# A change to a kernel

A Trainium2 kernel in raw Bass. Each change is traced through the code before it is run; then its result is given, and at the end why.

## The inputs

From the reference program:

~~~python
D_MODEL = 1024
BATCH = 1
SEQ = 512
DEPTH = 2
CHUNK = 64
EPS = 1e-6
HEAD_DIM = 64
ATTN_WIDTH = D_MODEL // 2
ATTN_HEADS = ATTN_WIDTH // HEAD_DIM
ROPE_DIM = HEAD_DIM // 4
ROPE_THETA = 500000.0
IDX_HEADS = 4
IDX_DIM = 64
IDX_SCALE = (IDX_DIM ** -0.5) * (IDX_HEADS ** -0.5)
TOPK_MAX = 256
QBLOCK = 64
CONV_WIDTH = D_MODEL // 2
CONV_GROUPS = 8
CONV_K = 3
N_BRANCH = 2
MLP_HIDDEN = 4 * D_MODEL
PROJ_SIZES = (ATTN_WIDTH, ATTN_WIDTH, ATTN_WIDTH, IDX_HEADS * IDX_DIM, IDX_DIM, IDX_HEADS,
              CONV_WIDTH, CONV_WIDTH, CONV_WIDTH, N_BRANCH * D_MODEL)
IN_COLS = sum(PROJ_SIZES)
DEPTH_2 = 1
ATTN_WIDTH_2 = D_MODEL // 2
ATTN_HEAD_DIM = 64
N_ATTN_HEADS = ATTN_WIDTH_2 // ATTN_HEAD_DIM
MLSTM_WIDTH = D_MODEL - ATTN_WIDTH_2
N_MLSTM_HEADS = 4
MLSTM_HEAD_DIM = MLSTM_WIDTH // N_MLSTM_HEADS
MLSTM_CHUNK = 64
CONV_WIDTH_2 = 4
DILATED_PATTERNS = ((128, 1), (512, 4), (2048, 16))
ATTN_BLOCK = 128
ATTN_SCALE = ATTN_HEAD_DIM ** -0.5
N_MOD = 6
def setup_inputs(seed=0):
    out = dict(first_inputs(seed))
    for name, value in second_inputs(seed + 1).items():
        if name != "x":
            out[name + "_2"] = value
    return out
def setup_inputs(seed=0):
    import zlib
    import numpy as np
    out = dict(_drawn_inputs(seed))
    spreads = {}
    factors = {'g_mix_2': 5.21,
     'b_conv_2': 64.0,
     'b_igate_2': 64.0,
     'q_norm_g_2': 8.0,
     'k_norm_g_2': 8.0,
     'mlstm_norm_g_2': 22.047,
     'g_ffn_2': 11.193}
    for name, (base, spread) in spreads.items():
        noise = np.random.default_rng([zlib.crc32(name.encode()), seed]).standard_normal(out[name].shape)
        drawn = base * np.exp(spread * noise) if base else spread * noise
        out[name] = __import__('jax').numpy.asarray(drawn.astype(out[name].dtype))
    for name, factor in factors.items():
        out[name] = (out[name] * factor).astype(out[name].dtype)
    return out
~~~

## The kernel

This version passes the check below. Parts that the changes do not touch are left out, as marked.

~~~python
import numpy as np
from contextlib import ExitStack
import concourse.bass as bass
from concourse import mybir
F32 = mybir.dt.float32
F32R = mybir.dt.float32r
ALU = mybir.AluOpType
ACT = mybir.ActivationFunctionType
AX_X = mybir.AxisListType.X
P = 128
S = 512
D = 1024
KT = D // P
# ... lines 14 to 16 left out
TOPK = min(256, S // 4)
ATT = HEADS * HD
AT = ATT // P
TT = S // P
# ... lines 21 to 23 left out
FF_TILES = [8, 8, 6]
# ... lines 25 to 28 left out
BLK = 2048
ROW, FIRST_FREE = 4 * S, 16512
B_IQ, B_IK, B_Q, B_K, B_V, B_CONV, B_G1, B_YCONV, B_G0, B_YATT, B_MIX, B_MLP = 0, 1, 2, 4, 6, 8, 14, 18, 20, 24, 26, 30
LAYER_BLOCKS = B_MLP + 8 * CHUNKS
C_QA, C_KA, C_VA, C_IF, C_QM, C_KM, C_VM, C_OG, C_OUT, C_FF = 0, 2, 4, 6, 7, 9, 11, 13, 15, 19
HEAD2_SLOTS = [t for t in range(2 * C_IF, 2 * C_OUT) if t != 2 * C_IF + 1]
F_ROW = 32
SECOND_BLOCKS = C_FF + sum(n + 4 for n in FF_TILES)
# ... lines 37 to 39 left out
SECOND_BANKS += [(t - T_FF) % 4 for t in range(T_FF, T_FF + 2 * (SECOND_BLOCKS - C_FF))]
BANK_USES = [SECOND_BANKS[:t].count(b) for t, b in enumerate(SECOND_BANKS)]
BLOCKS = LAYERS * LAYER_BLOCKS + SECOND_BLOCKS
def first_tile(j):
    return 2 * j + 2 * min(max(j - B_YCONV, 0), 2) + 2 * min(max(j - B_YATT, 0), 2)
LAYER_TILES = first_tile(LAYER_BLOCKS)
# ... lines 46 to 66 left out
def nth(layer, per_layer, k, step=1):
    return layer * (per_layer * step) + k * step + step
def two_blocks(nc, weights, ada, c_rows, consts, rope, tri_bias, mult_bias, tri_mask, layer_params, params, x_in, selectors, out):
    with ExitStack() as ctx:
# ... lines 71 to 73 left out
        x = sb("x", [P, KT, S])
        a_hi = sb("a_hi", [P, KT, S], F32R)
        a_lo = sb("a_lo", [P, KT, S], F32R)
        w_raw = sb("w_raw", [P, 2, BLK])
        w_hi = sb("w_hi", [P, 2, BLK], F32R)
        w_lo = sb("w_lo", [P, 2, BLK], F32R)
        v = sb("v", [P, TT, ATT])
        y_hi = sb("y_hi", [P, AT, S], F32R)
        y_lo = sb("y_lo", [P, AT, S], F32R)
        g = sb("g", [P, KT, S])
        cs_rope = sb("cs_rope", [P, 2, S])
        mrows = sb("mrows", [F_ROW + MH, 2, S])
        kc = sb("kc", [P, K_N])
        rms = sb("rms", [P, S])
        mt = sb("mt", [P, S])
        one = ExitStack()
        q = sb("q", [P, AT, S], F32, one)
        k = sb("k", [P, AT, S], F32, one)
        iqk = sb("iqk", [P, 3, S], F32, one)
# ... lines 93 to 96 left out
        b_hi = sb("b_hi", [P, KT, S], F32R, two)
        b_lo = sb("b_lo", [P, KT, S], F32R, two)
        two.close()
        one.enter_context(nc.sbuf_tensor("region_1", [P, 2 * KT * S], F32))
        ctx.enter_context(one)
        yc_all = sb("yc", [P, KT * S + 2 * TT * MH])
# ... lines 103 to 106 left out
        mod = sb("mod", [P, 48])
# ... lines 108 to 121 left out
        ps = [ctx.enter_context(nc.psum_tensor(f"ps{b}", [P, S], F32)) for b in range(8)]
        def sem(name):
            return ctx.enter_context(nc.semaphore(name))
# ... lines 125 to 136 left out
        tile_done = sem("tile_done")
# ... lines 138 to 202 left out
        qn_ss = sem("qn_ss")
        qn_ms = sem("qn_ms")
        qn_root = sem("qn_root")
        qn_spread = sem("qn_spread")
        qn_turned = sem("qn_turned")
        qk_normed = sem("qk_normed")
        v2_ready = sem("v2_ready")
        mc_first = sem("mc_first")
        mc_ready = sem("mc_ready")
        mc_tanh = sem("mc_tanh")
        mc_silu = sem("mc_silu")
        mv_ready = sem("mv_ready")
        og_ready = sem("og_ready")
        row_hi = sem("row_hi")
        row_split = sem("row_split")
        f_ready = sem("f_ready")
        f_log = sem("f_log")
        m_rows = sem("m_rows")
        m_exp = sem("m_exp")
        a_turned = sem("a_turned")
        a_cols = sem("a_cols")
        m_bc = sem("m_bc")
        m_scores = sem("m_scores")
        m_gap = sem("m_gap")
        m_decay = sem("m_decay")
        m_probs = sem("m_probs")
        m_num = sem("m_num")
        m_sq = sem("m_sq")
        m_ms = sem("m_ms")
        m_root = sem("m_root")
        m_spread = sem("m_spread")
        m_turned = sem("m_turned")
        m_out = sem("m_out")
        m_hi = sem("m_hi")
# ... lines 237 to 242 stand in the diff
        def wcols(t, slot, deep, kt, c0, n):
            return t[:, slot, :].rearrange("p (k c) -> p k c", k=deep)[:, kt, c0:c0 + n]
        rot_m, ident, ones, half = (kc[:, c:c + P] for c in (K_ROT, K_ID, K_ONES, K_HALF))
        iq, ik = iqk[:, 0:2, :], iqk[:, 2:3, :]
        pr2 = iqk[:, :, :].rearrange("p a b -> p (a b)")[:, 0:TRI[TT]]
        probs, turned_probs = (pr, pr2), (pt, pr)
        acc = yc[:, KT - 1, :]
        shift_row = g[0:2, 2, 0:2 * P]
        nms, nroot, ntmp = g[:, 2, :], g[:, 3, :], g[:, 6, :]
        ada_w = v
        c_row, *ada_p = (yc[:, c:c + 2, :].rearrange("p a b -> p (a b)") for c in (0, 2, 4))
        mv_end = TT * MH * (P + 2)
        mv = yc_all[:, 0:mv_end].rearrange("p (t h c) -> p t h c", t=TT, h=MH)
        mq, mk = yc_all[:, mv_end:].rearrange("p (h t) -> p h t", h=MH), g[:, 0:4, :]
        og = [cs_rope[:, 0, :], mt[:, :], iq[:, 0, :], iq[:, 1, :]]
        tri = cs_rope[:, 1, 0:P]
        sel, iw_rows = mrows[:, 0, :], mrows[0:MH, 1, :]
        row_a, row_b, row_e, row_g = g[0:MH, 6, :], g[0:MH, 7, :], mrows[0:MH, 1, :], rms[0:MH, :]
        row_parts, sel_parts = (b_hi[0:F_ROW + MH, e, :] for e in range(2))
        key_bank = (ps[4][:, :], ps[5][:, 0:384], ps[6][:, 0:256], ps[5][:, 384:512])
        query_bank = (ps[5][:, 384:512], ps[6][:, 0:256], ps[5][:, 0:384], ps[4][:, :])
        def score_bank(i, e):
            return {3: ps[4 + e][:, :], 2: ps[4 + e][:, 0:384], 1: ps[6][:, 256 * e:256 * e + 256],
                    0: ps[4 + e][:, 384:512]}[i]
        gained_acc, gain_sq = yc[:, KT - 2, :], qcol[:, 2, 0:KT]
        m_bank, m_pr = (ps[3][:, :], ps[2][:, :], ps[7][:, :], ps[7][:, :]), (bias, pr)
        num_bank = [ps[b][:, 0:2 * (P + 2)].rearrange("p (t c) -> p t c", t=2) for b in (3, 2)]
        rope_tiles = [iq[:, 0, :], iq[:, 1, :], ik[:, 0, :], *(q[:, i, :] for i in range(AT)), *(k[:, i, :] for i in range(AT))]
        rope_group = [g[:, 4, :], g[:, 5, :], g[:, 6, :]]
        def rotary(r, e):
            group = [r < end for _, end in ROPE_GROUPS].index(True)
            at = ROTARY * (2 * (r - ROPE_GROUPS[group][0]) + e)
            return rope_tiles[r][HD * e:HD * e + ROTARY, :], rope_group[group][at:at + ROTARY, :]
        first_sq = [ps[b][:, :] for b in (3, 4, 5, 7)] * 2
        def f32(ap):
            return ap.bitcast(F32)
        @block.sync
        def _(sync):
            for e in range(4):
                piece = slice(e * BLK // 4, (e + 1) * BLK // 4)
                sync.dma_start(w_raw[:, 0, piece], weights[0][:, piece]
                               ).then_inc(w0_loaded[e] if e < 3 else w_loaded[0], 16)
                if e == 0:
                    for n in range(2):
                        sync.dma_start(x[:, n, :], x_in[n * P:(n + 1) * P]).then_inc((x_first, x_loaded[0])[n], 16)
                else:
                    sync.dma_start(x[:, 2 * e:2 * e + 2, :], x_in[2 * e * P:2 * (e + 1) * P].rearrange(
                        "(n p) t -> p n t", p=P)).then_inc(x_loaded[e], 16)
            sync.dma_start(w_raw[:, 1, :], weights[1]).then_inc(w_loaded[1], 16)
            for dst, src in ((kc[:, :], consts), (cs_rope[:, :, :], rope), (bias[:, 0:P], tri_bias)):
                sync.dma_start(dst, src).then_inc(setup_loaded, 16)
            with sync.Fori(1, BLOCKS // 2) as pair:
                for s in range(2):
                    sync.wait_ge(w_lo_ready, pair * 8 + 4 * (s - 1))
                    sync.dma_start(w_raw[:, s, :], weights[bass.ds(pair * 2 + s, 1)].rearrange("a p n -> p (a n)")
# ... lines 298 to 307 stand in the diff
                piece = slice(e * BLK // 4, (e + 1) * BLK // 4)
                nc.gpsimd.tensor_tensor(w_lo[:, s, piece], w_raw[:, s, piece], f32(w_hi[:, s, piece]), ALU.subtract
                                        ).then_inc(w_lo_ready, 1)
            for s in range(2):
                for e in range(4):
                    pool.wait_ge(first_hi, 4 * s + e + 1)
                    low_piece(s, e)
            def split(n, s):
                pool.wait_ge(w_hi_ready, n - 1)
                for e in range(4):
                    low_piece(s, e)
            with pool.Fori(1, BLOCKS // 2) as pair:
                for s in range(2):
                    split(pair * 2 + s, s)
            split(BLOCKS - 1, (BLOCKS - 1) % 2)
        @block.tensor
        def _(pe):
            def low_parts(L, first):
                waited = set()
                def low(kt, deep=KT):
                    part = kt * 4 // deep
                    if part not in waited:
                        waited.add(part)
                        pe.wait_ge(w_lo_ready, nth(L, 4 * LAYER_BLOCKS, first + part))
                return low
            def product(o, s, deep, depth, c0, m, hi, lo, low, tiles=1, between=None, at=5):
                for kt in range(depth):
                    low(kt, deep)
                    if between is not None and kt == at:
                        between()
                    wh, wl = wcols(w_hi, s, deep, kt, c0, m), wcols(w_lo, s, deep, kt, c0, m)
                    nc.tensor.matmul(o, wh, hi(kt), start=kt == 0, stop=False)
                    nc.tensor.matmul(o, wh, lo(kt), start=False, stop=False)
                    last = nc.tensor.matmul(o, wl, hi(kt), start=False, stop=kt == depth - 1)
                last.then_inc(tile_done, tiles)
            def tile(L, t, s, deep, c0, hi, lo, low, m=P, depth=None, uses=None, tiles=1, between=None, at=5):
                pe.wait_ge(bank_free[t % 4], nth(L, LAYER_TILES // 4, t // 4 if uses is None else uses))
                product(ps[t % 4][0:m, :], s, deep, depth or deep, c0, m,
                        lambda kt: hi[:, kt, :], lambda kt: lo[:, kt, :], low, tiles, between, at)
            def tile_pair(o, s, src, ready, low, depth=KT, deep=None):
                for kt in range(depth):
                    ready(kt)
                    low(kt, deep or depth)
                    for u in range(len(o)):
                        wh, wl = (wcols(w, s, deep or depth, kt, u * P, P) for w in (w_hi, w_lo))
                        nc.tensor.matmul(o[u], wh, src[0][:, kt, :], start=kt == 0, stop=False)
                        nc.tensor.matmul(o[u], wh, src[1][:, kt, :], start=False, stop=False)
                        last = nc.tensor.matmul(o[u], wl, src[0][:, kt, :], start=False, stop=kt == depth - 1)
                        if kt == depth - 1:
                            last.then_inc(tile_done, 1)
            def high_first(o, s, hi_ready, lo_ready, count, low):
                for kt in range(KT):
                    low(kt)
                    pe.wait_ge(hi_ready, count(kt))
                    parts = [[wcols(w, s, KT, kt, u * P, P) for w in (w_hi, w_lo)] for u in range(2)]
# ... lines 363 to 366 left out
                    for u in range(2):
                        last = nc.tensor.matmul(o[u], parts[u][0], a_lo[:, kt, :], start=False, stop=kt == KT - 1)
                        if kt == KT - 1:
                            last.then_inc(tile_done, 1)
            def token_tiles(L, t, s, tokens, half, low, uses):
                for tt in tokens:
# ... lines 373 to 375 left out
                    for kt in range(AT):
# ... lines 377 to 379 left out
                        wh, wl = (wcols(w, s, AT, kt, 0, 4 * P) for w in (w_hi, w_lo))
                        nc.tensor.matmul(ps[b][:, :], ah, wh, start=n == 0, stop=False)
                        nc.tensor.matmul(ps[b][:, :], ah, wl, start=False, stop=False)
                        last = nc.tensor.matmul(ps[b][:, :], al, wh, start=False, stop=n == KT - 1)
                    if half == 1:
                        last.then_inc(tile_done, 1)
                if half == 0 and tokens[-1] == TT - 1:
# ... lines 387 to 398 left out
            def scores(L, pair, part):
                if part == 1:
                    pe.wait_ge(masked, nth(L, TT * HEADS, 2 * TT * pair + 2))
                for i, e in SCORE_ORDER[part]:
                    rows = slice(HD * e, HD * e + HD)
# ... lines 404 to 425 left out
            def beside(L, s):
# ... lines 427 to 442 left out
                if LOGIT_SLOT <= s < LOGIT_SLOT + IDX_HEADS:
# ... lines 444 to 448 left out
                    for i, e in LOGIT_ORDER[part]:
                        rows = slice(HD * e, HD * e + HD)
# ... lines 451 to 468 left out
            for _ in range(WARM_UP):
                nc.tensor.matmul(ps[6][:, 0:2 * P], f32(b_hi[:, 0, 0:P]), f32(b_hi[:, 0, 0:2 * P]), start=True, stop=True)
            with pe.Fori(0, LAYERS) as L:
                for j in range(B_MLP):
# ... lines 473 to 483 left out
                    elif B_YCONV <= j < B_G0 or B_YATT <= j < B_MIX:
                        if j == B_YATT:
                            for u in range(4):
                                pe.wait_ge(bank_free[(t + u) % 4], nth(L, LAYER_TILES // 4, (t + u) // 4))
                            tile_pair([ps[(t + u) % 4][:, :] for u in range(4)], s, (y_hi, y_lo),
                                      lambda kt: pe.wait_ge(y_split, nth(L, AT, kt)), low, depth=AT)
                            continue
# ... lines 491 to 496 left out
                    else:
                        src = (b_hi, b_lo) if j >= B_MIX else (a_hi, a_lo)
                        if j == B_IQ:
# ... lines 500 to 504 left out
                            continue
                        if j == B_MIX:
# ... lines 507 to 510 left out
                            continue
# ... lines 512 to 516 left out
                def chunk(c, first, last):
                    for b in range(8):
                        low = low_parts(L, c * 32 + 4 * (B_MLP + b))
                        if first and b == 0:
# ... lines 521 to 525 left out
                            continue
                        if b == 4:
                            for u in range(2):
                                pe.wait_ge(bank_free[u], nth(L, LAYER_TILES // 4, c * 4 + (first_tile(B_MLP) + 8) // 4))
                            tile_pair((ps[0][:, :], ps[1][:, :]), 0, (b_hi, b_lo),
                                      lambda kt: pe.wait_ge(h_split, nth(L, 8 * CHUNKS, c * 8 + kt)), low)
                            continue
                        for u in range(2):
                            n = 2 * b + u
                            pe.wait_ge(bank_free[n % 4], nth(L, LAYER_TILES // 4, c * 4 + (first_tile(B_MLP) + n) // 4))
                            src = (a_hi, a_lo) if b < 4 else (b_hi, b_lo)
# ... lines 537 to 562 left out
            def shift_rows(s, e):
                pe.wait_ge(shift_split, e + 1)
                for kt in range(KT):
                    for w in (w_hi, w_lo):
                        last = nc.tensor.matmul(ps[7][0:2, 0:2 * P], shift_parts[:, kt, :], wcols(w, s, KT, kt, 0, 2 * P),
                                                start=kt == 0 and w is w_hi, stop=kt == KT - 1 and w is w_lo)
# ... lines 569 to 581 left out
            def plain_pair(s, low):
                for u in range(2):
                    pe.wait_ge(bank_free[u], nth(L, LAYER_TILES // 4, BANK_USES[u]))
                for kt in range(KT):
# ... lines 586 to 593 left out
                    parts = [[wcols(w, s, KT, kt, u * P, P) for w in (w_hi, w_lo)] for u in range(2)]
# ... lines 595 to 598 left out
                    for u in range(2):
                        last = nc.tensor.matmul(ps[u][:, :], parts[u][0], a_lo[:, kt, :], start=False, stop=kt == KT - 1)
                        if u == 0 and kt == KT - 1:
                            last.then_inc(tile_done, 1)
                    if kt < KT - 1:
                        last.then_inc(plain_used, 1)
                last.then_inc(tile_done, 1)
            def plain_gates(s, low):
                for u in range(2):
                    pe.wait_ge(bank_free[u], nth(L, LAYER_TILES // 4, BANK_USES[T_FF + u]))
                for kt in range(KT):
# ... lines 610 to 615 left out
                    parts = [[wcols(w, s, KT, kt, u * P, P) for w in (w_hi, w_lo)] for u in range(2)]
                    for u in range(2):
                        nc.tensor.matmul(ps[u][:, :], parts[u][0], b_hi[:, kt, :], start=kt == 0, stop=False)
                        nc.tensor.matmul(ps[u][:, :], parts[u][1], b_hi[:, kt, :], start=False, stop=False)
                    pe.wait_ge(gate_split, kt + 1)
                    for u in range(2):
                        last = nc.tensor.matmul(ps[u][:, :], parts[u][0], b_lo[:, kt, :], start=False, stop=kt == KT - 1)
                        if kt == KT - 1:
                            last.then_inc(tile_done, 1)
# ... lines 625 to 661 left out
            for j in range(C_OUT):
                s, t = j % 2, 2 * j
                low = low_parts(L, 4 * j)
                if j == 0:
                    plain_pair(s, low)
                    continue
# ... lines 668 to 722 left out
                last.then_inc(m_turned, 1)
            lows = [low_parts(L, 4 * j) for j in range(C_OUT, C_FF)]
            def attended(n):
                j, t = C_OUT + n // 4, T_OUT + n
                if n == 0:
                    pe.wait_ge(y_split, nth(L, AT, AT - 1))
                pe.wait_ge(bank_free[n % 2], nth(L, LAYER_TILES // 4, BANK_USES[t]))
                product(ps[n % 2][:, :], j % 2, AT, AT, n % 4 * P, P, lambda kt: y_hi[:, kt, :], lambda kt: y_lo[:, kt, :],
                        lows[j - C_OUT])
            pe.wait_ge(mc_silu, 2 * MH)
            pe.wait_ge(mv_ready, 1)
            pe.wait_ge(a_cols, 1)
            m_products(0)
            attended(0)
            attended(1)
            for h in range(MH):
                if h + 2 < MH:
                    m_maxima(h + 2)
                m_values(h)
                if h + 1 < MH:
                    m_products(h + 1)
                    attended(h + 2)
            m_turn(0)
            m_turn(1)
            for n in range(5, KT):
                attended(n)
            m_turn(2)
            m_turn(3)
            for n in range(4):
                pe.wait_ge(bank_free[n], nth(L, LAYER_TILES // 4, BANK_USES[T_OUT + KT + n]))
            tile_pair([ps[n][:, :] for n in range(4)], (C_OUT + 2) % 2, (a_hi, a_lo),
                      lambda kt: pe.wait_ge(m_split, kt + 1), lows[2], depth=AT)
            for n in range(4):
                t = T_OUT + KT + 4 + n
# ... lines 757 to 762 stand in the diff
                    t = T_FF + 2 * (j - C_FF)
                    low = low_parts(L, 4 * j)
                    if j == C_FF:
                        plain_gates(j % 2, low)
                        j += 1
                        continue
                    if j == C_FF + 1:
                        for u in range(2):
                            pe.wait_ge(bank_free[2 + u], nth(L, LAYER_TILES // 4, BANK_USES[t + u]))
                        tile_pair((ps[2][:, :], ps[3][:, :]), j % 2, (a_hi, a_lo), normed_ready(1), low)
                        j += 1
                        continue
                    for u in range(2):
                        tile(L, SECOND_BANKS[t + u], j % 2, KT, u * P, a_hi, a_lo, low, uses=BANK_USES[t + u])
                    j += 1
                for b in range(4):
                    t = T_FF + 2 * (j - C_FF)
                    low = low_parts(L, 4 * j)
                    if b == 0:
                        for u in range(2):
                            pe.wait_ge(bank_free[SECOND_BANKS[t + u]], nth(L, LAYER_TILES // 4, BANK_USES[t + u]))
                        tile_pair([ps[SECOND_BANKS[t + u]][:, :] for u in range(2)], j % 2, (b_hi, b_lo),
                                  lambda kt: pe.wait_ge(h_split, nth(L, 8 * CHUNKS, hid + kt)), low, depth=nt, deep=KT)
# ... lines 786 to 791 stand in the diff
        @block.scalar
        def _(act):
            def w_split(L, n, at=0):
                act.wait_ge(w_loaded[n % 2], nth(L, LAYER_BLOCKS // 2, at * 4 + n // 2, 16))
                nc.scalar.activation(w_hi[:, n % 2, :], w_raw[:, n % 2, :], ACT.Copy).then_inc(w_hi_ready, 1)
            def x_parts(n, gain, square_first=False):
                if square_first:
                    nc.scalar.activation(g[:, n % 2, :], x[:, n, :], ACT.Square).then_inc(x_sq, 1)
                nc.scalar.activation(a_hi[:, n, :], x[:, n, :], ACT.Copy, scale=gain).then_inc(x_hi, 1)
                if not square_first:
                    nc.scalar.activation(g[:, n % 2, :], x[:, n, :], ACT.Square).then_inc(x_sq, 1)
            def root(L, which):
                nc.scalar.activation(warm[:, :], ones[:, 0:1], ACT.Sqrt)
                act.wait_ge(ms_ready, nth(L, 2, which))
                nc.scalar.activation(rms_col[:, 8:12], rms_col[:, 4:8], ACT.Sqrt).then_inc(root_ready, 1)
            def exps(L, pair, part):
                for n, (i, e) in enumerate(MASK_ORDER[part]):
                    act.wait_ge(masked, nth(L, TT * HEADS, 2 * TT * pair + 3 * part + n))
                    row = probs[e][:, TRI[i]:TRI[i + 1]]
                    nc.scalar.activation(row, row, ACT.Exp, scale=-1.0, bias=peak[:, e, i:i + 1],
                                         accum_out=peak[:, e, 8 + i:9 + i])
                    if part == 1 and n == 1:
                        act.drain().then_inc(exps_done, 1)
                if part == 1:
                    act.drain().then_inc(exps_done, 1)
            def turned(L, h):
                act.wait_ge(probs_turned, nth(L, HEADS, h))
                to = turned_probs[h % 2]
                nc.scalar.activation(to[:, TRT[0]:TRT[1]], ps[4][:, :], ACT.Copy)
                nc.scalar.activation(to[:, TRT[1]:TRT[2]], ps[5][:, 0:384], ACT.Copy)
                nc.scalar.activation(to[:, TRT[3]:TRT[4]], ps[5][:, 384:512], ACT.Copy)
                nc.scalar.activation(to[:, TRT[2]:TRT[3]], ps[6][:, 0:256], ACT.Copy)
                act.drain().then_inc(pt_ready, 1)
            def pair_out(L, pair):
                act.wait_ge(pair_done, nth(L, AT, pair))
# ... lines 827 to 831 left out
            def first_piece(s, e):
                piece = slice(e * BLK // 4, (e + 1) * BLK // 4)
                nc.scalar.activation(w_hi[:, s, piece], w_raw[:, s, piece], ACT.Copy).then_inc(first_hi, 1)
# ... lines 835 to 898 left out
            def value_tile(L, tt):
                t = first_tile(B_V) + tt
                act.wait_ge(tile_done, nth(L, LAYER_TILES, t))
                nc.scalar.activation(v[:, tt, :], ps[t % 4][:, :], ACT.Copy, scale=rms_col[:, tt:tt + 1]
                                     ).then_inc(bank_free[t % 4], 1)
            with act.Fori(0, LAYERS) as L:
                for j in range(B_MLP):
                    t0, t1 = first_tile(j), first_tile(j + 1)
                    if j == B_IQ:
                        act.wait_ge(tile_done, nth(L, LAYER_TILES, 1))
# ... lines 909 to 912 left out
                        continue
                    if j == B_V:
# ... lines 915 to 919 left out
                        continue
                    if j == B_V + 1:
# ... lines 922 to 924 left out
                        act.wait_ge(tile_done, nth(L, LAYER_TILES, t1 - 1))
# ... lines 926 to 929 left out
                        continue
                    for t in range(t0, t1):
                        act.wait_ge(tile_done, nth(L, LAYER_TILES, t))
# ... lines 933 to 939 left out
                        elif j < B_MIX:
                            n = t - first_tile(B_YATT)
                            act.wait_ge(merged_ready, nth(L, KT, n))
                            nc.scalar.activation(b_hi[:, n, :], g[:, n, :], ACT.Copy, scale=0.5).then_inc(merged_hi, 1)
# ... lines 944 to 954 left out
                def chunk(c, last):
                    for n in range(16):
                        act.wait_ge(tile_done, nth(L, LAYER_TILES, c * 16 + (first_tile(B_MLP) + n)))
# ... lines 958 to 964 left out
                        for m in {0: (), 1: (0, 1)}.get(n, (n,) if n < 8 else ()):
                            act.wait_ge(h_ready, nth(L, 8 * CHUNKS, c * 8 + m))
                            nc.scalar.activation(b_hi[:, m, :], g[:, 6 + m % 2, :], ACT.Copy).then_inc(h_hi, 1)
# ... lines 968 to 977 left out
            nc.scalar.activation(shift_parts[:, :, 0], mod[:, 0:KT], ACT.Copy).then_inc(shift_hi, 1)
            act.wait_ge(ms_ready, nth(L, 2, 0))
            nc.scalar.activation(qcol[:, 1, 0:2 * TT], qcol[:, 0, 0:2 * TT], ACT.Sqrt).then_inc(root_ready, 1)
            def modulated(base, shift):
                for n in range(KT):
# ... lines 983 to 987 left out
                    if e == 1 and n == 6:
                        act.wait_ge(tile_done, nth(L, LAYER_TILES, T_FF + 1))
# ... lines 990 to 992 left out
                    if base == 0 and n == KT - 1:
                        act.wait_ge(tile_done, nth(L, LAYER_TILES, 1))
                    nc.scalar.activation(a_hi[:, n, :], g[:, 4 + n % 2, :], ACT.Identity,
                                         bias=mod[:, shift + n:shift + n + 1]).then_inc(xm_hi, 1)
# ... lines 997 to 1006 left out
            for j in range(C_OUT):
                for u in range(2):
                    t = 2 * j + u
                    b = t % 4
                    if j in (C_VA + 1, C_VM + 1):
                        if u:
                            act.wait_ge(tile_done, nth(L, LAYER_TILES, t))
# ... lines 1014 to 1016 left out
                    else:
                        act.wait_ge(tile_done, nth(L, LAYER_TILES, t))
# ... lines 1019 to 1038 left out
                    if j in (C_VA + 1, C_VM + 1):
                        first = C_VA if j < C_IF else C_VM
                        for tt in (2 * u, 2 * u + 1):
                            n = 2 * first + tt
                            act.wait_ge(tile_done, nth(L, LAYER_TILES, n))
# ... lines 1044 to 1104 left out
            for h in range(MH + 2):
# ... lines 1106 to 1110 left out
                if h == MH:
                    m_sqrt(0, slice(0, 2))
                    act.wait_ge(tile_done, nth(L, LAYER_TILES, T_OUT + 3))
# ... lines 1114 to 1116 left out
            m_sqrt(1, slice(2, MH))
            for h in range(2, MH):
                m_high(h)
                if h == 2:
                    act.wait_ge(tile_done, nth(L, LAYER_TILES, T_OUT + KT - 1))
                    w_split(L, C_OUT + 3)
            nc.scalar.activation(shift_parts[:, :, 0], mod[:, 3 * KT:4 * KT], ACT.Copy).then_inc(shift_hi, 1)
            for n in range(KT):
                act.wait_ge(tile_done, nth(L, LAYER_TILES, T_OUT + KT + n))
# ... lines 1126 to 1129 left out
                nc.scalar.activation(b_hi[:, n, :], x[:, n, :], ACT.Copy, scale=gs[:, KT + n:KT + n + 1]).then_inc(gate_hi, 1)
# ... lines 1131 to 1134 left out
            for nt in FF_TILES:
                for b in range(nt + 4):
                    t = T_FF + 2 * (j - C_FF)
                    for u in range(2):
                        act.wait_ge(tile_done, nth(L, LAYER_TILES, t + u))
                        if u and C_FF < j < SECOND_BLOCKS - 2:
# ... lines 1141 to 1145 left out
                        elif b < nt and b % 2 == 0:
# ... lines 1147 to 1152 left out
                        elif b < nt:
                            n = hid + b - 1 + u
                            act.wait_ge(h_ready, nth(L, 8 * CHUNKS, n))
                            nc.scalar.activation(b_hi[:, n - hid, :], g[:, 6 + u, :], ACT.Copy).then_inc(h_hi, 1)
                    j += 1
                hid += nt
        @block.vector
        def _(dve):
            def tt(out_, a, b_, op):
                return nc.vector.tensor_tensor(out_, a, b_, op)
            def take(L, t, out_, scale):
                dve.wait_ge(tile_done, nth(L, LAYER_TILES, t))
                tt(out_, ps[t % 4][:, :], scale, ALU.mult).then_inc(bank_free[t % 4], 1)
            def refined(out_, root_, mean, y):
# ... lines 1167 to 1172 left out
                nc.vector.scalar_tensor_tensor(out_, root_, 1.5, y, ALU.add, ALU.mult)
                dve.drain()
            def refine(y, root_, mean, tmp, out_sem=None):
# ... lines 1176 to 1181 left out
                nc.vector.tensor_scalar(tmp, tmp, -0.5, 1.5, ALU.mult, ALU.add)
# ... lines 1183 to 1186 left out
            def norm(L, which, copy=True):
                dve.wait_ge(ss_done, nth(L, 2, which))
                nc.vector.tensor_scalar(rms_col[:, 4:8], ps[6][:, 0:TT], 1.0 / D, EPS, ALU.mult, ALU.add
# ... lines 1190 to 1198 left out
            def low(L, n, k_, gain, gained=False):
                if n == KT - 1:
                    squares(L, n, k_, gained)
                dve.wait_ge(x_hi, nth(L, 2 * KT, k_))
                nc.vector.scalar_tensor_tensor(a_lo[:, n, :], x[:, n, :], gain, f32(a_hi[:, n, :]), ALU.mult,
                                               ALU.subtract).then_inc(x_split, 1)
                if n < KT - 1:
                    squares(L, n, k_, gained)
            def squares(L, n, k_, gained=False, end=KT - 1):
# ... lines 1208 to 1214 left out
                else:
                    last = tt(acc, acc, sq, ALU.add)
                    if gained:
                        last = nc.vector.scalar_tensor_tensor(gained_acc, sq, gain_sq[:, n:n + 1], gained_acc,
                                                              ALU.mult, ALU.add)
                if n == end:
                    last.then_inc(sq_summed, 1)
            nc.vector.memset(f32(b_hi[:, 0, 0:2 * P]), 0.0).then_inc(warm_set, 1)
# ... lines 1223 to 1225 left out
            nc.vector.memset(mod[:, :], 0.0)
            dve.wait_ge(params_loaded, 16)
            for n in range(KT):
# ... lines 1229 to 1233 left out
                for m in {3: (0,), 5: (1,), 6: (2,), 7: (3, 4, 5, 6, 7)}.get(n, ()):
# ... lines 1235 to 1237 left out
                    else:
                        tt(acc, acc, first_sq[m], ALU.add).then_inc(sq_added, 1)
# ... lines 1240 to 1242 left out
            def mask_scores(L, pair, part, scale):
                dve.wait_ge(scores_done, nth(L, HEADS, 2 * pair + part))
                nc.vector.memset(nudge[:, :], 0.0)
                for i, e in MASK_ORDER[part]:
                    nc.vector.tensor_tensor_reduce(out=probs[e][:, TRI[i]:TRI[i + 1]], in0=score_bank(i, e),
                                                   in1=bias[:, TRI[i]:TRI[i + 1]], scale=-scale, scalar=3.0e38,
                                                   op0=ALU.add, op1=ALU.min, accum_out=peak[:, e, i:i + 1]
# ... lines 1250 to 1262 left out
            def gated_conv(L, t):
                i = t - first_tile(B_YCONV)
                dve.wait_ge(gate_tanh, nth(L, 2 * KT, i))
                dve.wait_ge(tile_done, nth(L, LAYER_TILES, t))
                nc.vector.scalar_tensor_tensor(yc[:, i, :], g[:, i, :], 1.0, ps[t % 4][:, :], ALU.add, ALU.mult
                                               ).then_inc(bank_free[t % 4], 1)
            def convolve(L, s):
# ... lines 1270 to 1274 left out
                elif kind == 1:
# ... lines 1276 to 1281 left out
                    for back in (1, 2):
                        dve.drain()
                        nc.vector.scalar_tensor_tensor(second[:, back:], first[:, 0:S - back], w[2 - back],
                                                       second[:, back:], ALU.mult, ALU.add)
# ... lines 1286 to 1290 left out
            def beside(L, s, t):
# ... lines 1292 to 1296 left out
                for group, (r0, r1) in enumerate(ROPE_GROUPS):
                    if s == ROPE_SLOT[r1 - 1] + 3:
# ... lines 1299 to 1304 left out
                        tt(plain, plain, swapped, ALU.add).then_inc(rope_turned, 1)
                if s == 2:
                    dve.wait_ge(tile_done, nth(L, LAYER_TILES, 2))
                    tt(ik[0:HD, 0, :], ps[2][0:HD, :], rms[0:HD, :], ALU.mult)
                    tt(ik[HD:P, 0, :], ps[2][0:HD, :], rms[0:HD, :], ALU.mult).then_inc(bank_free[3], 1)
                    iws = slice(HD, HD + IDX_HEADS)
# ... lines 1311 to 1319 left out
                if LOGIT_SLOT <= s < LOGIT_SLOT + IDX_HEADS:
# ... lines 1321 to 1329 left out
                    if part == 1:
                        for other in (pt, pr)[:1 + pair]:
                            tt(bias[:, TRI[1]:], bias[:, TRI[1]:], other[:, TRI[1]:], ALU.add)
# ... lines 1333 to 1369 left out
                if s in GATE_SLOT:
                    i = GATE_SLOT.index(s)
                    dve.wait_ge(tile_done, nth(L, LAYER_TILES, t))
# ... lines 1373 to 1378 left out
            def modulation_gain(e):
                gain, scale = ((SP_GMIX, KT), (SP_GFFN, 4 * KT))[e]
                to = gs[:, e * KT:(e + 1) * KT]
                nc.vector.scalar_tensor_tensor(to, mod[:, scale:scale + KT], 1.0, sp[:, gain:gain + KT],
                                               ALU.add, ALU.mult)
# ... lines 1384 to 1386 left out
            with dve.Fori(0, LAYERS) as L:
# ... lines 1388 to 1391 left out
                def merged_low(n):
                    dve.wait_ge(merged_hi, nth(L, KT, n))
                    nc.vector.scalar_tensor_tensor(b_lo[:, n, :], g[:, n, :], 0.5, f32(b_hi[:, n, :]), ALU.mult,
                                                   ALU.subtract).then_inc(merged_split, 1)
                for n in range(KT):
                    t = first_tile(B_YATT) + n
                    dve.wait_ge(gate_tanh, nth(L, 2 * KT, KT + n))
                    dve.wait_ge(tile_done, nth(L, LAYER_TILES, t))
                    nc.vector.scalar_tensor_tensor(g[:, n, :], g[:, n, :], 1.0, ps[t % 4][:, :], ALU.add, ALU.mult
                                                   ).then_inc(bank_free[t % 4], 1)
                    dve.drain()
                    tt(g[:, n, :], g[:, n, :], yc[:, n, :], ALU.add).then_inc(merged_ready, 1)
# ... lines 1404 to 1406 left out
                def x_add(t, n, done):
                    last = tt(x[:, n, :], x[:, n, :], ps[t % 4][:, :], ALU.add)
# ... lines 1409 to 1411 left out
                for n in range(KT):
                    t = first_tile(B_MIX) + n
                    dve.wait_ge(tile_done, nth(L, LAYER_TILES, t))
# ... lines 1415 to 1419 left out
                def chunk(c, last_chunk):
# ... lines 1421 to 1425 left out
                    def ada_product(n):
# ... lines 1427 to 1432 left out
                        for e in range(2):
                            last = nc.vector.tensor_tensor_reduce(
                                out=ada_p[e], in0=ada_w[:, 2 * e:2 * e + 2, :].rearrange("p a b -> p (a b)"), in1=c_row, scale=1.0,
                                scalar=0.0, op0=ALU.mult, op1=ALU.add, accum_out=ada_s[:, e:e + 1])
                        last.then_inc(ada_used, 1)
                        dve.drain()
                        tt(mod[:, bass.ds(col, 2)], ada_s[:, :], sp[:, bass.ds(col + SP_BADA, 2)], ALU.add)
                    def h_low(n):
                        dve.wait_ge(h_hi, nth(L, 8 * CHUNKS, c * 8 + n))
                        tt(b_lo[:, n, :], g[:, 6 + n % 2, :], f32(b_hi[:, n, :]), ALU.subtract).then_inc(h_split, 1)
                        dve.drain()
                    for n in range(8):
                        dve.wait_ge(tile_done, nth(L, LAYER_TILES, c * 16 + (first_tile(B_MLP) + n)))
# ... lines 1446 to 1455 left out
                    if last_chunk:
# ... lines 1457 to 1460 left out
                        nc.vector.scalar_tensor_tensor(next_gain[:, :], lp[:, LP_GNEXT:LP_GNEXT + KT],
                                                       lp[:, LP_INNER:LP_INNER + 1], next_gain[:, :], ALU.mult, ALU.add)
                        dve.drain()
                    for n in range(8, 16):
                        if last_chunk and n == 15:
                            low_next(n - 9)
                        dve.wait_ge(tile_done, nth(L, LAYER_TILES, c * 16 + (first_tile(B_MLP) + n)))
# ... lines 1468 to 1480 left out
            nc.vector.tensor_scalar(mean[:, 0:TT], ps[6][:, 0:TT], 1.0 / D, EPS, ALU.mult, ALU.add)
            dve.drain()
            nc.vector.scalar_tensor_tensor(mean[:, TT:2 * TT], mean[:, 0:TT], EPS, ps[4][:, 0:TT], ALU.mult, ALU.add
# ... lines 1484 to 1491 left out
            def shift_low(e):
                dve.wait_ge(shift_hi, e + 1)
                tt(shift_parts[:, :, 1], mod[:, 3 * KT * e:3 * KT * e + KT], f32(shift_parts[:, :, 0]), ALU.subtract
# ... lines 1495 to 1502 left out
            def modulated(base, e, shift):
                def xm_low(n):
                    dve.wait_ge(xm_hi, base + n + 1)
                    nc.vector.scalar_tensor_tensor(a_lo[:, n, :], g[:, 4 + n % 2, :], mod[:, shift + n:shift + n + 1],
                                                   f32(a_hi[:, n, :]), ALU.add, ALU.subtract).then_inc(xm_split, 1)
# ... lines 1508 to 1516 left out
            for t in range(2):
                dve.wait_ge(tile_done, nth(L, LAYER_TILES, t))
# ... lines 1519 to 1525 left out
            def qk_columns(e):
                dve.wait_ge(qn_ss, AT * (e + 1))
                nc.vector.tensor_scalar(qcol[:, 0, :], ps[6][:, 0:32], 1.0 / HD, EPS, ALU.mult, ALU.add).then_inc(qn_ms, 1)
# ... lines 1529 to 1546 left out
            for j in range(C_OUT):
                for u in range(2):
# ... lines 1549 to 1557 left out
                    if j == C_IF:
                        dve.wait_ge(tile_done, nth(L, LAYER_TILES, t))
                        row, col, at = (row_b, SP_BF, F_ROW) if u else (row_a, SP_BI, 0)
                        nc.vector.tensor_scalar(row, ps[(t - u) % 4][at:at + MH, :], sp[at:at + MH, col:col + 1], None,
                                                ALU.add).then_inc(bank_free[(t - u + 1 - u) % 4], 1)
# ... lines 1563 to 1567 left out
                    if t == 2 * C_VM + 2:
# ... lines 1569 to 1573 left out
                        nc.vector.tensor_tensor_scan(row_b, row_e, row_g, 0.0, ALU.mult, ALU.add)
# ... lines 1575 to 1579 left out
                        tt(row_b, row_b, row_g, ALU.add).then_inc(m_rows, 1)
# ... lines 1581 to 1585 left out
                    if C_QM <= j < C_VM:
# ... lines 1587 to 1589 left out
                        for back in (1, 2, 3):
                            w = SP_WCONV + 8 * (3 - back) + i
                            last = nc.vector.scalar_tensor_tensor(o[:, back:], ps[b][:, 0:S - back], sp[:, w:w + 1],
                                                                  o[:, back:], ALU.mult, ALU.add)
# ... lines 1594 to 1600 left out
                    if C_QM <= j < C_VM:
                        dve.wait_ge(mc_tanh, i + 1)
                        dst = mq[:, i, :] if i < MH else mk[:, i - MH, :]
                        nc.vector.scalar_tensor_tensor(dst, mt[:, :], 1.0, o, ALU.add, ALU.mult
# ... lines 1605 to 1621 left out
            def m_means(heads):
# ... lines 1623 to 1632 left out
                nc.vector.scalar_tensor_tensor(ms, ms, 1.0 / P, den, ALU.mult, ALU.add).then_inc(m_ms, 1)
# ... lines 1634 to 1640 left out
            def m_gated(h):
                dve.wait_ge(m_turned, h + 1)
                nc.vector.scalar_tensor_tensor(g[:, 4 + h, :], og[h], 1.0, ps[4 + h][:, :], ALU.add, ALU.mult
# ... lines 1644 to 1648 left out
            def attended(n):
                dve.wait_ge(tile_done, nth(L, LAYER_TILES, T_OUT + n))
                nc.vector.scalar_tensor_tensor(x[:, n, :], ps[n % 2][:, :], mod[:, 2 * KT + n:2 * KT + n + 1],
                                               x[:, n, :], ALU.mult, ALU.add).then_inc(bank_free[n % 2], 1)
            m_mask(0)
            for h in range(MH):
                if h == MH - 1:
                    m_means(slice(0, 2))
# ... lines 1657 to 1668 left out
                if h == MH - 1:
                    m_inverse(0, slice(0, 2))
# ... lines 1671 to 1677 left out
            late = slice(2, MH)
# ... lines 1679 to 1692 left out
            def gate_low(n):
                dve.wait_ge(gate_hi, n + 1)
                nc.vector.scalar_tensor_tensor(b_lo[:, n, :], x[:, n, :], gs[:, KT + n:KT + n + 1], f32(b_hi[:, n, :]),
                                               ALU.mult, ALU.subtract).then_inc(gate_split, 1)
            shift_low(1)
            for n in range(KT):
                t = T_OUT + KT + n
                dve.wait_ge(tile_done, nth(L, LAYER_TILES, t))
                nc.vector.scalar_tensor_tensor(x[:, n, :], ps[n % 4][:, :], mod[:, 2 * KT + n:2 * KT + n + 1],
                                               x[:, n, :], ALU.mult, ALU.add).then_inc(bank_free[n % 4], 1)
                dve.drain().then_inc(x_ready, 1)
                if n > 0:
                    squares(L, n - 1, KT + n - 1)
                    gate_low(n - 1)
            squares(L, KT - 1, 2 * KT - 1)
            gate_low(KT - 1)
            norm(L, 1, copy=False)
            modulated(KT, 1, 3 * KT)
            shift_taken(1)
            for u in range(2):
                dve.wait_ge(tile_done, nth(L, LAYER_TILES, T_FF + u))
                tt(g[:, u, :], ps[u][:, :], rms[:, :], ALU.mult).then_inc(bank_free[u], 1)
                dve.drain().then_inc(gate_scaled, 1)
            j, hid = C_FF, 0
            for nt in FF_TILES:
                def h_low(n):
                    dve.wait_ge(h_hi, nth(L, 8 * CHUNKS, n))
                    tt(b_lo[:, n - hid, :], g[:, 6 + n % 2, :], f32(b_hi[:, n - hid, :]), ALU.subtract
                       ).then_inc(h_split, 1)
                for b in range(nt):
                    if b % 2:
                        for u in range(2):
                            t, n = T_FF + 2 * (j - C_FF) + u, hid + b - 1 + u
                            dve.wait_ge(tile_done, nth(L, LAYER_TILES, t))
                            dve.wait_ge(silu_done, n + 1)
                            b_ = SECOND_BANKS[t]
                            tt(g[:, 6 + u, :], ps[b_][:, :], g[:, u if n < 2 else 4 + u, :], ALU.mult
                               ).then_inc(bank_free[b_], 1)
                            dve.drain().then_inc(h_ready, 1)
                        for u in range(2):
                            h_low(hid + b - 1 + u)
                        dve.drain()
# ... lines 1735 to 1740 stand in the diff
                                                          ALU.mult, ALU.add)
                    last.then_inc(bank_free[SECOND_BANKS[t]], 1)
                    if nt == FF_TILES[-1]:
                        dve.drain().then_inc(x_final, 1)
                j += 4
                hid += nt
def rope_constants():
    half = HD // 8
    inv = (1.0 / (np.float32(500000.0) ** (np.arange(0, 2 * half, 2, dtype=np.float32) / np.float32(2 * half)))).astype(np.float32)
    ang = np.arange(S, dtype=np.float32)[:, None] * inv[None, :]
    c = np.zeros((P, 2, S), np.float32)
    for f in range(P):
        c[f, 0, :] = np.cos(ang[:, f % half])
        c[f, 1, :] = np.sin(ang[:, f % half])
    return c
def constant_matrices():
    half = ROTARY // 2
    m = np.zeros((P, K_N), np.float32)
    for base in range(0, P, ROTARY):
        for i in range(half):
            m[base + half + i, K_ROT + base + i] = -1.0
            m[base + i, K_ROT + base + half + i] = 1.0
    for base in (0, HD):
        m[base:base + HD, K_HALF + base:K_HALF + base + HD] = 1.0
    m[:, K_ID:K_ID + P] = np.eye(P, dtype=np.float32)
    m[:, K_ONES:K_ONES + P] = 1.0
    return m
def key_biases():
    t = np.arange(P)
    near = np.where(t[None, :] < (t[:, None] // 64 + 1) * 64, 0.0, NEG).astype(np.float32)
    many = np.zeros((P, TRI[TT]), np.float32)
    for i in range(TT):
        rel = (i * P + t[:, None]) - np.arange((i + 1) * P)[None, :]
        n = sum(((rel >= 0) & (rel % d == 0) & (rel <= w)).astype(np.float32) for w, d in ((128, 1), (512, 4), (2048, 16)))
        many[:, TRI[i]:TRI[i + 1]] = np.where(n > 0, 8.0 * np.log(np.maximum(n, 1.0)), NEG)
    return near, many
def kernel(**inputs):
# ... lines 1778 to 1780 left out
    def blocks(w):
        depth, cols = w.shape
        wide = BLK * P // depth if depth in (512, 1024) else 256
        n = -(-cols // wide)
        full = np.zeros((max(depth, 512) if depth == 512 else 1024, n * wide), w.dtype)
        full[:depth, :cols] = w
        return full.reshape(-1, P, n, wide).transpose(2, 1, 0, 3).reshape(n, P, BLK)
    parts = []
    for l in range(LAYERS):
        w = a["w_in"][l]
        cut = np.split(w, np.cumsum([512, 512, 512, 256, 64, 4, 512, 512, 512, 1024]), axis=1)
        wq, wk, wv, wiq, wik, wiw, wb, wc, wh, wg0, wg1 = cut
        parts += [blocks(wiq), blocks(np.concatenate([wik, wiw], axis=1)), blocks(wq), blocks(wk), blocks(wv[:512]),
                  blocks(wv[512:])]
        for pair in range(2):
            parts += [blocks(m[:, 256 * pair:256 * pair + 256]) for m in (wc, wh, wb)]
# ... lines 1797 to 1809 left out
    for nt in FF_TILES:
        for i in range(0, nt, 2):
            parts += [blocks(a[m][0][:, at + P * i:at + P * i + 256]) for m in ("w_gate_2", "w_up_2")]
        parts += [blocks(a["w_down_2"][0][at:at + P * nt])]
        at += P * nt
# ... lines 1815 to 1855 left out
    args.append(nc.dram_tensor("out", (D, S), F32, kind="ExternalOutput").ap())
# ... lines 1857 to 1859 left out
~~~

## The check

Each version is built for the chip and then run in the instruction-level simulator with its race detector on. The run must end, and the outputs must be finite and agree with the reference within bounds. A version can fail by a data race, a semaphore race, a deadlock, NaN or inf, wrong values, a read of memory that it has not written, or a refusal by the build. The simulator fills memory that was never written with NaN and refuses most reads of bytes that still belong to an earlier tile. The race detector takes semaphore waits and drains, with what follows from them, as order. Queue order serves between TensorE's matmuls and transposes, except in the row-tile case below; on another engine it does not order a compute instruction's write after an earlier compute instruction's read, whatever the distance. It also counts as data races, when nothing orders them, two engines on one PSUM bank and 32-partition quadrant, reads included; two matmuls from different row tiles of one tiling mode into one bank and quadrant; and two Pool instructions in which different Q7 cores both read or both write the same 16 partitions, the cores being counted from each operand's start partition. A wait on an engine's compute instruction covers its earlier compute instructions. Most reads of SBUF or PSUM bytes last written under another tensor's name are refused, padding included.

## Change 1, to the kernel above

~~~diff
--- before.py
+++ after.py
@@ -237,6 +237,7 @@
         m_split = sem("m_split")
         silu_done = sem("silu_done")
         x_final = sem("x_final")
+        halves_done = sem("halves_done")
         stored = sem("stored")
         block = ctx.enter_context(nc.Block())
         yc = yc_all[:, 0:KT * S].rearrange("p (k t) -> p k t", k=KT)
@@ -298,10 +299,14 @@
                                    ).then_inc(w_loaded[s], 16)
             sync.wait_ge(w_lo_ready, 4 * (BLOCKS - 2))
             sync.dma_start(w_raw[:, 0, :], weights[BLOCKS - 1]).then_inc(w_loaded[0], 16)
-            for n in range(KT):
+            for n in range(KT - 1):
                 sync.wait_ge(x_final, n + 1)
                 sync.dma_start(out[n * P:(n + 1) * P, :], x[:, n, :]).then_inc(stored, 16)
-            sync.wait_ge(stored, 16 * KT)
+            for e in range(2):
+                tokens = slice(e * S // 2, (e + 1) * S // 2)
+                sync.wait_ge(x_final, KT + e)
+                sync.dma_start(out[(KT - 1) * P:, tokens], x[:, KT - 1, tokens]).then_inc(stored, 16)
+            sync.wait_ge(stored, 16 * (KT + 1))
         @block.gpsimd
         def _(pool):
             def low_piece(s, e):
@@ -757,6 +762,15 @@
                 pe.wait_ge(bank_free[n], nth(L, LAYER_TILES // 4, BANK_USES[t]))
                 product(ps[n][:, :], (C_OUT + 3) % 2, AT, AT, n * P, P, lambda kt: a_hi[:, kt, :], lambda kt: a_lo[:, kt, :],
                         lows[3])
+            def half_tile(e, s, depth, c0, low):
+                o, tokens = ps[4 + e][:, 0:S // 2], slice(e * S // 2, (e + 1) * S // 2)
+                for kt in range(depth):
+                    low(kt)
+                    wh, wl = wcols(w_hi, s, KT, kt, c0, P), wcols(w_lo, s, KT, kt, c0, P)
+                    nc.tensor.matmul(o, wh, b_hi[:, kt, tokens], start=kt == 0, stop=False)
+                    nc.tensor.matmul(o, wh, b_lo[:, kt, tokens], start=False, stop=False)
+                    last = nc.tensor.matmul(o, wl, b_hi[:, kt, tokens], start=False, stop=kt == depth - 1)
+                last.then_inc((halves_done, tile_done)[e], 1)
             j, hid = C_FF, 0
             for nt in FF_TILES:
                 for b in range(nt):
@@ -786,6 +800,10 @@
                         j += 1
                         continue
                     for u in range(2):
+                        if j == SECOND_BLOCKS - 1 and u:
+                            for e in range(2):
+                                half_tile(e, j % 2, nt, u * P, low)
+                            continue
                         tile(L, SECOND_BANKS[t + u], j % 2, KT, u * P, b_hi, b_lo, low, depth=nt, uses=BANK_USES[t + u])
                     j += 1
                 hid += nt
@@ -1735,6 +1753,18 @@
                     j += 1
                 for n in range(KT):
                     t = T_FF + 2 * (j - C_FF) + n
+                    if nt == FF_TILES[-1] and n == KT - 1:
+                        for e in range(2):
+                            tokens = slice(e * S // 2, (e + 1) * S // 2)
+                            if e == 0:
+                                dve.wait_ge(halves_done, 1)
+                            else:
+                                dve.wait_ge(tile_done, nth(L, LAYER_TILES, t))
+                            nc.vector.scalar_tensor_tensor(x[:, n, tokens], ps[4 + e][:, 0:S // 2],
+                                                           mod[:, 5 * KT + n:5 * KT + n + 1], x[:, n, tokens],
+                                                           ALU.mult, ALU.add)
+                            dve.drain().then_inc(x_final, 1)
+                        continue
                     dve.wait_ge(tile_done, nth(L, LAYER_TILES, t))
                     last = nc.vector.scalar_tensor_tensor(x[:, n, :], ps[SECOND_BANKS[t]][:, :],
                                                           mod[:, 5 * KT + n:5 * KT + n + 1], x[:, n, :],
~~~

### Trace

1. Hunks in order.
   - Semaphores: adds `halves_done`.
   - Sync: the output loop now stores feature tiles 0 to 6 whole. Tile 7 goes in two 256-token halves after `x_final` 8 and 9, and the last wait is `stored >= 16 * (KT + 1)`.
   - PE helper: `half_tile` writes `ps[4+e][:, 0:256]` from `w_hi`/`w_lo` and `b_hi`/`b_lo`, incrementing `halves_done` (e=0) or `tile_done` (e=1).
   - PE loop: at `j == SECOND_BLOCKS - 1`, u=1, two `half_tile` calls replace `tile`.
   - DVE: for the last FF chunk and n=7, two half updates of `x[:, 7, tokens]` read `ps[4]` and `ps[5]`, each followed by a drain that increments `x_final`. The `bank_free` increment of that tile goes.

2. Does PE enter the new branch exactly once? `SECOND_BLOCKS = C_FF + sum(n + 4 ...)` = 19 + 12 + 12 + 10 = 53. PE advances j once per block: 19 to 30, 31 to 42, 43 to 52. The last chunk has b = 0..3 at j = 49..52. Block 49 takes the `b == 0` pair and its `continue`. Block 52 has u=0 through `tile` and u=1 through the halves. The inner `continue` only ends the u trip, so `j += 1` still runs. One entry.

3. Does DVE name the same tile? In the last chunk DVE has j = 49 during the n loop, because `j += 4` comes after it. At n=7, t = T_FF + 2*30 + 7 = T_FF + 67. PE's block 52, u=1 is T_FF + 2*33 + 1 = T_FF + 67. The indices agree. `nt == FF_TILES[-1]` is 6 only for the third chunk, since the others are 8, so the first two chunks keep the old path.

4. `tile_done` count. The replaced product incremented it by 1. Now half 0 adds nothing to it and half 1 adds 1. The total is unchanged, and the value for T_FF+67 appears only when half 1's last matmul completes. ACT's loop waits `tile_done` for the same t and still gets it. PE is the only incrementer in the printed lines, so the semaphore stays clean.

5. `halves_done`: one increment, by half 0's last matmul, and one wait for 1, by DVE. The Trainium skill's TensorE page states that matmuls complete in program order, so the increment covers all 18 matmuls of that half. The name is created before the block opens. How many semaphores the elided lines take is not shown; the Trainium skill gives 256 per core, and one more name is a small addition to a list that spans roughly 115 lines.

6. `bank_free`. The removed product waited on `bank_free[SECOND_BANKS[t]]`, and that wait is gone for banks 4 and 5. The removed DVE increment belonged to T_FF+67, the final tile of all. PE's later waits on any bank: none, since block 52's u=0 tile has already waited. Nothing starves.

7. Who else holds banks 4 and 5, now that no wait guards the write? Printed users are `key_bank`/`score_bank`, ACT's `turned` reads, the mean computation from `ps[4]`, and `m_gated`, which reads `ps[4 + h]` on DVE. All stand before the FF loops in their engines' programs. The last chunk's `tile_pair` on PE waits `h_split` for every kt. `h_split` is incremented by DVE in `h_low`, which follows `m_gated` in DVE order, so a wait on it covers DVE's older reads. `h_low` itself waits `h_hi` from ACT, whose ACTIVATE follows ACT's older reads of banks 4 to 6. Both engines' old readers are therefore ordered before `half_tile`. Printed FF-phase lines outside the new halves do not use banks 4 and 5.

8. Could an older PE write from a smaller row tile conflict with these full 128-row matmuls? Such writes (scores on rows `HD * e`) were consumed by DVE or ACT before the chain in step 7. That chain gives semaphore order, not just queue order. Closed.

9. Bank conflict between the halves: while DVE reads `ps[4]`, PE writes `ps[5]`. PE's half 1 never touches bank 4, and half 0 is complete before DVE starts on it. DVE touches `ps[5]` only after the `tile_done` wait. The two accumulation groups are in separate banks, so each `start=True` clears only its own written-bits. Had both shared one bank, this would have been a race; `ps[4 + e]` avoids it.

10. Operands. `wcols(..., KT, kt, 128, 128)` with 8 deep by 256 columns yields the same columns 128:256 as the old u=1 tile. The moving operand is `b_hi[:, kt, 0:256]` or `256:512`, both float32r, with 256 output fp32 columns = 1 KiB in one bank. The stationary/moving pairs are wh·hi, wh·lo, wl·hi, as in `product`. Start is at kt=0 on the first matmul only, stop on the last at kt=5.

11. Weight readiness: `low(kt)` uses `deep=KT`, giving parts 0,0,1,1,2,2 for kt 0..5, the same as the tile call. The u=0 tile of this block already waited on those parts through the same `waited` set. `w_lo` slot 52 % 2 = 0 is block-even, as before. No later load reuses either slot. `b_hi`/`b_lo` entries 0..5 were waited for at b=0, and their next writer does not exist.

12. DVE data. The previous write of `x[:, 7, :]` was in the second chunk. Between it and the new read lie the third chunk's `dve.drain()` calls after `h_low`. The two halves write disjoint tokens, 0:256 and 256:512, with a drain between them. `mod[:, 47]` has been read unchanged at n=7 before. Only one input is in PSUM; the other tensor is in SBUF.

13. `x_final`: n = 0..6 give 7 increments, the halves give 8 and 9. Sync waits 1..7, then `KT + 0` = 8 and `KT + 1` = 9. Each increment is on a drain, after the write. The DMA of tokens 0:256 runs while DVE writes 256:512, with no common byte.

14. Output: rows 896:1024, columns 0:256 and 256:512, 128 partitions each, cover the last tile once. DMA count = 7 + 2 = 9, giving 144, and the wait is 16 * 9 = 144. Every increment is needed for that value, so no early pass is possible.

15. Deadlock check: PE's halves need nothing from DVE beyond u=0's bank wait. That wait needs reads of older tiles, which DVE performs before n=7. DVE's n=6 wait is met by PE's u=0 tile. Sync depends only on DVE by then. No cycle.

16. Weighing. No fault was found. The riskiest access is the unguarded first write to `ps[4]` and `ps[5]`; the line that closes it is the `h_split` wait in the last chunk's `tile_pair`, with `h_hi` behind it for ACT. The remaining doubt is the elided bank users and the semaphore total. The version is expected to pass.

Verdict before the run: it passes the check (chance of passing: 94 in 100).

### Result

The version passed the check. It also gave the right result on a Trainium2 chip.

## Why change 1 passed

A near version deadlocked:

~~~text
DeadlockException: Deadlock detected!
simulate(): machine quiescent with 5 timeline(s) still parked — deadlock:
  The program has branches, so an instruction said to be still to come may never run.
  Core 0: ACT is stuck at I-11683 (UnconditionalBranch, just after kernel.py:814): tile_done (Sem118) is 377 and must be >= 378. Everything found on this core that adds to it has run; PE I-7454 (Matmult, kernel.py:346) is the last in program order.
  Core 0: PE is stuck at I-11688 (EventSemaphore, just after kernel.py:772): barrier_Pool_Activation_PE_DVE_SP_release (Sem97) is 0 and must be >= 1. PL I-11695 (EventSemaphore) would add 4, but comes 1 instruction after I-11694, where PL is stuck.
[cut]
~~~

From that version to this one:

~~~diff
--- before.py
+++ after.py
@@ -771,5 +771,5 @@
                     nc.tensor.matmul(o, wh, b_lo[:, kt, tokens], start=False, stop=False)
                     last = nc.tensor.matmul(o, wl, b_hi[:, kt, tokens], start=False, stop=kt == depth - 1)
-                last.then_inc(halves_done, 1)
+                last.then_inc((halves_done, tile_done)[e], 1)
             j, hid = C_FF, 0
             for nt in FF_TILES:
@@ -1757,5 +1757,8 @@
                         for e in range(2):
                             tokens = slice(e * S // 2, (e + 1) * S // 2)
-                            dve.wait_ge(halves_done, e + 1)
+                            if e == 0:
+                                dve.wait_ge(halves_done, 1)
+                            else:
+                                dve.wait_ge(tile_done, nth(L, LAYER_TILES, t))
                             nc.vector.scalar_tensor_tensor(x[:, n, tokens], ps[4 + e][:, 0:S // 2],
                                                            mod[:, 5 * KT + n:5 * KT + n + 1], x[:, n, tokens],
~~~

The split replaces the last tile's `product`, which ended in `last.then_inc(tile_done, tiles)`. The place most easily broken is that count, because DVE is not its only waiter. The scalar engine's loop still runs `act.wait_ge(tile_done, nth(L, LAYER_TILES, t + u))` for every FF tile, the last included. `last.then_inc((halves_done, tile_done)[e], 1)` keeps the total: the first half signals its own semaphore, and the second adds the one `tile_done`.

In the near version both halves incremented `halves_done`. Its message shows ACT with `tile_done` at 377, needing 378, with every increment run. The last one in program order came from a `Matmult` at `kernel.py:346`, likely `product` for the u=0 tile of the last block. DVE had been moved to `halves_done`, so its own wait did not expose the loss. PE was parked at the end barrier. The rule comes from the code's exact counts and from the message.

The other risk is the first write to `ps[4]` and `ps[5]` with no bank wait. The last chunk's `h_split` waits order it after DVE's older reads, and DVE's `h_hi` waits bring in ACT's. Two banks also let PE write the second half while DVE reads the first; the PSUM page makes a shared bank and quadrant a collision. `x_final` reaches 9, and nine output DMAs give 144, the awaited value.

The trace in hindsight. Step 4 decided it: half 0 adds nothing to `tile_done`, half 1 adds one, and ACT still waits for that tile. The near version's count of 377 against 378 confirms this. No step's conclusion is found false, but step 7's list of printed users of banks 4 and 5 is incomplete: `first_sq` also names them, and DVE reads it before the layer loop, which the same `h_split` order covers. Recounted: blocks 43 to 52 for the last chunk, T_FF + 67 on both engines, 18 matmuls per half, and 7 + 2 = 9 stores for 144. Step 5 left the semaphore total open and step 7 rested partly on left-out bank users; the clean build and race check settle both for the simulator. The chip run shows a right result there too, though one right run does not by itself prove the absence of a race.

To carry over. When a tile's product is split and its completion moved to a new semaphore, list every engine that waits on the old count, and check that the split still adds exactly what the whole tile added, at its last matmul.
